# Two-layer transformer trunk with four attention variants and a gated FFN

A Trainium2 kernel in Tile, and a series of changes to it. Each change is traced through the code, then its result is given.

The kernel keeps the activations of 256 positions transposed in `x_all` and runs two layers of normalisation, four attention groups of four heads, an output projection and a gated FFN. Weights arrive as [128, 1024] blocks through sync-queue DMAs into "raw" buffers; ScalarE and VectorE split each block into `hi` and `lo` float32r halves, and TensorE accumulates three products per block in PSUM slots tagged "mm" or "at", four of each. Evacuations, attention steps and forget-gate work are Python generators in the queues `evacs`, `background` and `spare`; `tick()` advances each queue by one step after every weight block. `tc.manual_schedule()` keeps the written order on each engine, and Tile adds the semaphores for data and for slot reuse.

## The inputs

The reference program's inputs, by name, type and shape:

~~~text
x: float32 [1, 256, 2048]
w_in: float32 [2, 2048, 6148]
b_fgate: float32 [2, 4]
w_out: float32 [2, 2048, 2048]
diff_lq1: float32 [2, 64]
diff_lk1: float32 [2, 64]
diff_lq2: float32 [2, 64]
diff_lk2: float32 [2, 64]
diff_subln: float32 [2, 128]
attn_norm: float32 [2, 2048]
w_gate: float32 [2, 2048, 5632]
w_up: float32 [2, 2048, 5632]
w_down: float32 [2, 5632, 2048]
ffn_norm: float32 [2, 2048]
final_norm: float32 [2048]
~~~

## The kernel

This version passes the check below.

~~~python
import math
from collections import deque
from contextlib import ExitStack
import numpy as np
import concourse.bass as bass
import concourse.tile as tile
from concourse import mybir
from concourse._compat import with_exitstack
F32 = mybir.dt.float32
F32R = mybir.dt.float32r
BF16 = mybir.dt.bfloat16
AF = mybir.ActivationFunctionType
ALU = mybir.AluOpType
AX = mybir.AxisListType.X
PSUM = bass.MemoryType.PSUM
P = 128
D = 2048
S = 256
DEPTH = 2
WARM = 9
NH = 4
HD = 128
GW = NH * HD
NJ = D // P
FFN = 5632
NF = FFN // P
GC = 512
NFC = FFN // GC
EPS = 1e-6
SUB_EPS = 1e-5
NEG = -3.0e38
ORDER = ("diff", "moba", "sb", "fox")
COL0 = {"fox": 0, "moba": 3 * GW + NH, "diff": 6 * GW + NH, "sb": 9 * GW + NH}
FG0 = 3 * GW
STATIONARY = {"fox": "q", "moba": "q", "diff": "q", "sb": "k"}
HEAD0 = {"fox": 0, "moba": 4, "diff": 8, "sb": 12}
def turned(n):
    return np.arange(n).reshape(n // GC, 4, 4, 32).transpose(0, 2, 1, 3).reshape(-1)
def columns(name, which):
    c0 = COL0[name] + "qkv".index(which) * GW
    order = np.arange(GW)
    if which != "v":
        order = order.reshape(NH, 4, 32).transpose(1, 0, 2).reshape(-1)
    return c0 + order
TABLES = {"moba": (0, 256), "diff": (1024, 128)}
C_ID = 1536
C_ONE = C_ID + P
C_U = C_ONE + P
C_SL = C_U + P
C_KEEP = C_SL + P
C_TRI = C_KEEP
C_NU = C_TRI + P
C_NONE = C_NU + P
C_MQ = C_NONE + P
C_MK = C_MQ + P
C_ALL = C_MK + P
def constants():
    c = np.zeros((P, C_ALL), np.float32)
    pos = np.arange(S, dtype=np.float32)
    for name, dim in (("moba", HD), ("diff", HD // 2)):
        inv = (1.0 / (np.float32(10000.0) ** (np.arange(0, dim, 2, dtype=np.float32) / np.float32(dim)))).astype(np.float32)
        ang = (pos[:, None] * inv[None, :]).astype(np.float32)
        at, n = TABLES[name]
        for m, f in enumerate((np.cos, np.sin)):
            tab = np.tile(f(ang).reshape(2, P, -1, 1, 32), (1, 1, 1, NH, 1)).reshape(2, P, n)
            c[:, at + 2 * n * m:at + 2 * n * m + 2 * n] = tab.transpose(1, 0, 2).reshape(P, 2 * n)
    i = np.arange(P)[:, None]
    j = np.arange(P)[None, :]
    for at, m in ((C_ID, i == j), (C_ONE, i == i + 0 * j), (C_U, i > j), (C_TRI, i <= j), (C_SL, i < j)):
        c[:, at:at + P] = m
    c[:, C_NU:C_NU + P] = -1.0 * (i >= j)
    c[:, C_NONE:C_NONE + P] = -1.0
    c[:, C_MQ:C_MQ + P] = np.where(j > i, NEG, 0.0)
    c[:, C_MK:C_MK + P] = np.where(j <= i, NEG, 0.0)
    return c
V_GA, V_GF, V_WF, V_SUB, V_B, V_LAM = 0, 16, 32, 96, 97, 104
V_LAYER = V_LAM + 4 * 64
V_ALL = DEPTH * V_LAYER
def lay_out(inp):
    pd, pf = turned(D), turned(FFN)
    x_t = np.ascontiguousarray(inp["x"][0].T[pd].reshape(NJ, P, S).transpose(1, 0, 2))
    vec = np.zeros((P, V_ALL), np.float32)
    blocks = np.empty((sum(n for _, _, n in plan()), P, 1024), np.float32)
    at = 0
    def put(w, rows, cols, wide):
        nonlocal at
        m = w[rows][:, cols] if not isinstance(cols, slice) else w[rows, cols]
        k = 1024 // wide
        nb = m.shape[0] // (k * P)
        blocks[at:at + nb] = m.reshape(nb, k, P, wide).transpose(0, 2, 1, 3).reshape(nb, P, 1024)
        at += nb
    for l in range(DEPTH):
        w_in, every = inp["w_in"][l][pd], slice(None)
        v = vec[:, l * V_LAYER:(l + 1) * V_LAYER]
        v[:, V_GA:V_GA + 16] = inp["attn_norm"][l][pd].reshape(16, P).T
        v[:, V_GF:V_GF + 16] = inp["ffn_norm"][l][pd].reshape(16, P).T
        v[:, V_WF:V_WF + 64] = w_in[:, FG0:FG0 + NH].reshape(16, P, NH).transpose(1, 0, 2).reshape(P, 64)
        v[:, V_SUB] = inp["diff_subln"][l]
        v[:, V_B:V_B + NH] = inp["b_fgate"][l]
        for n, name in enumerate(("diff_lq1", "diff_lk1", "diff_lq2", "diff_lk2")):
            v[:, V_LAM + 64 * n:V_LAM + 64 * (n + 1)] = inp[name][l]
        for kind, what, nb in plan():
            if what[0] != l:
                continue
            if kind == "in":
                put(w_in, every, columns(*what[1:]), GC)
            elif kind == "out":
                order = np.concatenate([HEAD0[g] * P + np.arange(GW) for g in ORDER])
                put(inp["w_out"][l], order[what[2] * 256:what[2] * 256 + 256], np.arange(what[1] * GC, what[1] * GC + GC), GC)
            elif kind == "ffn":
                c = slice(what[1] * GC, what[1] * GC + GC)
                for n, name in enumerate(("w_gate", "w_up")):
                    blocks[at:at + NJ, :, n * GC:n * GC + GC] = inp[name][l][:, c][pd].reshape(NJ, P, GC)
                at += NJ
            else:
                put(inp["w_down"][l], pf, slice(what[1] * GC, what[1] * GC + GC), GC)
    fin = np.ascontiguousarray(np.broadcast_to(inp["final_norm"], (P, D)))
    return {"x_t": x_t, "vec": vec, "w": blocks, "consts": constants(), "fin": fin}
OUT_ORDER = [(c, kb) for c in range(2) for kb in range(6)] + [(c, kb) for c in range(2) for kb in range(6, 8)]
OUT_ORDER += [(c, kb) for c in range(2, 4) for kb in range(8)]
def plan():
    out = []
    for l in range(DEPTH):
        for g in ORDER:
            out += [("in", (l, g, which), 8) for which in ("vqk" if g == ORDER[0] else "qkv")]
        out += [("out", (l, c, kb), 1) for c, kb in OUT_ORDER]
        out += [("ffn", (l, c), NJ) for c in range(NFC)]
        out += [("down", (l, c), NFC * 2) for c in range(4)]
    return out
@with_exitstack
def trunk(ctx: ExitStack, tc: tile.TileContext, x_t, vec, w, consts, fin, y):
    nc = tc.nc
    V, A, G, T = nc.vector, nc.scalar, nc.gpsimd, nc.tensor
    cp = ctx.enter_context(tc.tile_pool(name="cp", bufs=1))
    big = ctx.enter_context(tc.tile_pool(name="big", bufs=1))
    wp = ctx.enter_context(tc.tile_pool(name="wp", bufs=3))
    tp = ctx.enter_context(tc.tile_pool(name="tp", bufs=2))
    ps = ctx.enter_context(tc.tile_pool(name="ps", bufs=4, space=PSUM))
    dr = ctx.enter_context(tc.tile_pool(name="dr", bufs=2, space=bass.MemoryType.DRAM))
    ctx.enter_context(tc.manual_schedule())
    n_blocks = sum(n for _, _, n in plan())
    raws, halves = {}, {}
    RAW, SPLIT = 4, 3
    def load(b):
        raws[b] = wp.tile([P, 1024], F32, name=f"raw{b}", tag="raw", bufs=RAW)
        nc.sync.dma_start(raws[b], w[b])
    def split_parts(b, parts=1):
        raw = raws.pop(b)
        hi = wp.tile([P, 1024], F32R, name=f"hi{b}", tag="hi", bufs=SPLIT)
        lo = wp.tile([P, 1024], F32R, name=f"lo{b}", tag="lo", bufs=SPLIT)
        n = 1024 // parts
        for i in range(parts):
            c = slice(i * n, i * n + n)
            A.activation(hi[:, c], raw[:, c], AF.Copy)
            V.tensor_tensor(lo[:, c], raw[:, c], hi[:, c].bitcast(F32), op=ALU.subtract)
            yield
        halves[b] = (hi, lo)
    def split(b):
        for _ in split_parts(b):
            pass
    vecs = cp.tile([P, V_ALL], F32, name="vecs")
    x_all = big.tile([P, NJ, S], F32, name="x_all")
    xs = [x_all[:, j] for j in range(NJ)]
    con = cp.tile([P, C_KEEP], F32, name="con")
    con_in = big.tile([P, C_ALL - C_KEEP], F32, name="con_in", tag="t13")
    nc.scalar.dma_start(vecs[:, :V_GF], vec[:, :V_GF])
    beside = {b: [(x_all[:, 2 * b:2 * b + 2], x_t[:, 2 * b:2 * b + 2])] for b in range(1, NJ // 2)}
    for b, (to, of, c0, c1) in enumerate([(con, consts, C_ID, C_KEEP), (con, consts, 1024, C_ID), (con, consts, 0, 1024),
                                          (vecs, vec, V_GF, V_ALL)]):
        beside[NJ // 2 + b] = [(to[:, c0:c1], of[:, c0:c1])]
    beside[NJ // 2 + 4] = [(con_in, consts[:, C_KEEP:])]
    raws[0] = wp.tile([P, 1024], F32, name="raw0", tag="raw", bufs=RAW)
    for j in range(2):
        nc.sync.dma_start(xs[j], x_t[:, j])
        nc.sync.dma_start(raws[0][:, j * 512:j * 512 + 512], w[0][:, j * 512:j * 512 + 512])
    loaded, done_split = 1, 0
    def run_ahead(b):
        nonlocal loaded, done_split
        while done_split < min(b + SPLIT, n_blocks):
            while loaded < min(done_split + RAW, n_blocks):
                for to, of in beside.get(loaded, ()):
                    nc.sync.dma_start(to, of)
                load(loaded)
                loaded += 1
            if done_split < NJ // 2:
                parts = split_parts(done_split, 1 if done_split else 2)
                for j in range(2 * done_split, 2 * done_split + 2):
                    halves_of_x(j, vcol(0, V_GA + j))
                    next(parts, None)
                for _ in parts:
                    pass
            else:
                split(done_split)
            done_split += 1
    def cst(at, n=P):
        return con[:, at:at + n]
    ident = cst(C_ID)
    id_bf = cp.tile([P, P], BF16, name="id_bf")
    mq_bf = cp.tile([P, P], BF16, name="mq_bf")
    mk_bf = cp.tile([P, P], BF16, name="mk_bf")
    con_r = cp.tile([P, 4, P], F32R, name="con_r")
    tri_r, nu_r, none_r, one_r = (con_r[:, n] for n in range(4))
    def vcol(l, at, n=1):
        return vecs[:, l * V_LAYER + at:l * V_LAYER + at + n]
    evacs, background, spare = deque(), deque(), deque()
    def step(queue):
        if queue:
            try:
                next(queue[0])
            except StopIteration:
                queue.popleft()
                return step(queue)
    def tick():
        step(evacs)
        step(background)
        step(spare)
    def finish(steps):
        while True:
            try:
                next(steps)
            except StopIteration as e:
                return e.value
    def drain(queue):
        while queue:
            step(queue)
    xh = {}
    state = {}
    def new_norm():
        state["acc"] = tp.tile([P, S], F32, name="acc", tag="acc", bufs=1)
    def square_sum(j):
        if j == 0:
            A.activation(state["acc"], xs[0], AF.Square)
        else:
            sq = tp.tile([P, S], F32, name="sq", tag="sq")
            A.activation(sq, xs[j], AF.Square)
            G.tensor_tensor(state["acc"], state["acc"], sq, op=ALU.add)
    def halves_of_x(j, gain, E=V):
        xh[j] = big.tile([P, 2 * S], F32R, name=f"xh{j}", tag=f"xh{j}")
        A.activation(xh[j][:, :S], xs[j], AF.Copy, scale=gain)
        E.scalar_tensor_tensor(xh[j][:, S:], xs[j], gain, xh[j][:, :S].bitcast(F32), op0=ALU.mult, op1=ALU.subtract)
    def inv_sqrt(out, v, n):
        t = tp.tile([P, 2, 8], F32, name="isq", tag="isq")
        A.activation(t[:, 0, :n], v, AF.Ln)
        A.activation(t[:, 0, :n], t[:, 0, :n], AF.Exp, scale=-0.5)
        V.tensor_tensor(t[:, 1, :n], t[:, 0, :n], t[:, 0, :n], op=ALU.mult)
        V.tensor_tensor(t[:, 1, :n], t[:, 1, :n], v, op=ALU.mult)
        V.tensor_scalar(t[:, 1, :n], t[:, 1, :n], -0.5, 1.5, op0=ALU.mult, op1=ALU.add)
        V.tensor_tensor(out, t[:, 0, :n], t[:, 1, :n], op=ALU.mult)
    def norm_steps(tag="at"):
        acc = state["acc"]
        yield
        pst = ps.tile([P, 512], F32, name="pss", tag=tag)
        for t in range(2):
            T.matmul(pst[:, t:t + 1], acc[:, t * P:(t + 1) * P], cst(C_ONE, 1), start=t == 0, stop=t == 1)
        yield
        v = tp.tile([P, 2], F32, name="v", tag="nv")
        V.tensor_scalar(v, pst[:, :2], 1.0 / D, EPS, op0=ALU.mult, op1=ALU.add)
        rcol = tp.tile([P, 2], F32, name="rcol", tag="rcol")
        inv_sqrt(rcol, v, 2)
        state["rcol"] = rcol
    def attn_norm_steps(l):
        yield from norm_steps()
        rq = tp.tile([P, 2], F32, name="rq", tag="rq")
        V.tensor_scalar(rq, state["rcol"], HD ** -0.5, None, op0=ALU.mult)
        state["rq"] = rq
    block = 0
    def in_product():
        outs = [ps.tile([P, GC], F32, name=f"in{t}", tag="mm") for t in range(2)]
        for kb in range(8):
            rows_block(x_source, outs, kb, 8)
        return outs
    def x_source(k):
        while k not in xh:
            step(evacs)
        return xh[k]
    def rows_block(source, outs, kb, n_b):
        nonlocal block
        run_ahead(block)
        hi, lo = halves.pop(block)
        for kk in range(2):
            wh, wl = hi[:, kk * GC:(kk + 1) * GC], lo[:, kk * GC:(kk + 1) * GC]
            xk = source(2 * kb + kk)
            first, last = kb == 0 and kk == 0, kb == n_b - 1 and kk == 1
            for t in range(2):
                xhi, xlo = xk[:, t * P:(t + 1) * P], xk[:, S + t * P:S + (t + 1) * P]
                T.matmul(outs[t], xlo, wh, start=first, stop=False)
                T.matmul(outs[t], xhi, wl, start=False, stop=False)
                T.matmul(outs[t], xhi, wh, start=False, stop=last)
        block += 1
        tick()
    def gate_up_product(tag):
        nonlocal block
        outs = [[ps.tile([P, GC], F32, name=f"{n}{t}", tag=tag) for t in range(2)] for n in ("gate", "up")]
        for k in range(NJ):
            run_ahead(block)
            hi, lo = halves.pop(block)
            xk = x_source(k)
            for t in range(2):
                xhi, xlo = xk[:, t * P:(t + 1) * P], xk[:, S + t * P:S + (t + 1) * P]
                for st, wt, first, last in ((xlo, hi, k == 0, False), (xhi, lo, False, False), (xhi, hi, False, k == NJ - 1)):
                    for n in range(2):
                        T.matmul(outs[n][t], st, wt[:, n * GC:(n + 1) * GC], start=first, stop=last)
            block += 1
            tick()
        return outs
    def turn_steps(get, back=None):
        tr = tp.tile([P, 2, GC], F32, name="tr", tag="tr", bufs=1)
        for t in range(2):
            V.transpose(tr[:, t], get(t))
        yield
        mem = dr.tile([2, 4, 32, 4, P], F32, name="mem", tag="mem")
        nc.sync.dma_start(mem.rearrange("t i r g n -> (i r) t (g n)"), tr)
        yield
        yield
        if back is None:
            back = tp.tile([P, 8, 4, 32], F32, name="back", tag="back", bufs=1)
        for g in range(4):
            nc.sync.dma_start(back[32 * g:32 * g + 32].rearrange("r a k n -> r a (k n)"),
                              mem[:, :, :, g].rearrange("t i r n -> r (t i) n"))
        yield
        yield
        return back.rearrange("p a k n -> p k a n")
    heads = {}
    def tmp(n, shape, name, dtype=F32):
        return big.tile(shape, dtype, name=name, tag=f"t{n}")
    def q_or_k_steps(name, which, outs, to, ready):
        z = tp.tile([P, 2, GC], F32, name="z", tag="g", bufs=1)
        if name in TABLES:
            at, n = TABLES[name]
            halves_of = lambda a: a.rearrange("p (s h n) -> p s h n", h=2, n=n)
            ms = tp.tile([P, 2, GC], F32, name="ms", tag="tr", bufs=1)
            for m, out in enumerate((z, ms)):
                for t in range(2):
                    tab = con[:, at + (2 * m + t) * n:at + (2 * m + t) * n + n]
                    V.scalar_tensor_tensor(out[:, t].rearrange("p (s n) -> p s n", n=n),
                                           outs[t].rearrange("p (s n) -> p s n", n=n), state["rcol"][:, t:t + 1],
                                           tab[:, None, :].to_broadcast([P, GC // n, n]), op0=ALU.mult, op1=ALU.mult)
            yield
            zh, mh = (a.rearrange("p t (s h n) -> p (t s) h n", h=2, n=n) for a in (z, ms))
            V.tensor_tensor(zh[:, :, 0], zh[:, :, 0], mh[:, :, 1], op=ALU.subtract)
            V.tensor_tensor(zh[:, :, 1], zh[:, :, 1], mh[:, :, 0], op=ALU.add)
        else:
            r = state["rq" if which == "q" else "rcol"]
            for t in range(2):
                A.activation(z[:, t], outs[t], AF.Copy, scale=r[:, t:t + 1])
        yield
        if which == STATIONARY[name]:
            new = yield from turn_steps(lambda t: z[:, t])
            A.activation(to.rearrange("p h (a n) -> p h a n", n=32), new, AF.Copy)
            yield
        else:
            yield from turn_steps(lambda t: z[:, t], to.rearrange("p h s -> p (h s)").rearrange("p (a h n) -> p a h n", h=NH, n=32))
        ready[which] = True
    def softmax_steps(scores, scale, p0, p1, rs, pair_scale=None):
        s0, s1 = scores
        mx = tp.tile([P, 8], F32, name="mx", tag="mx")
        n = 4 // len(s0)
        for i, s in enumerate(s0):
            V.tensor_reduce(mx[:, n * i:n * i + n], s, axis=AX, op=ALU.max, negate=True)
        for i in range(2):
            V.tensor_reduce(mx[:, 4 + 2 * i:6 + 2 * i], s1[i], axis=AX, op=ALU.max, negate=True)
        if scale != 1.0:
            V.tensor_scalar(mx, mx, scale, None, op0=ALU.mult)
        yield
        sums = tp.tile([P, 8], F32, name="sums", tag="sums")
        for u in range(4):
            A.activation(p0[:, u], s0[u // n][:, u % n], AF.Exp, bias=mx[:, u:u + 1], scale=scale, accum_out=sums[:, u:u + 1])
        yield
        for u in range(4):
            A.activation(p1[:, u], s1[u // 2][:, u % 2], AF.Exp, bias=mx[:, 4 + u:5 + u], scale=scale,
                         accum_out=sums[:, 4 + u:5 + u])
        yield
        V.reciprocal(rs, sums)
    def transpose_steps(p0, p1, units, t0, t1):
        a = ps.tile([P, 2, S], F32, name="pta", tag="at")
        b = ps.tile([P, 2, P], F32, name="ptb", tag="at")
        for i, u in enumerate(units):
            T.transpose(a[:, i, :P], p0[:, u], ident)
            T.transpose(a[:, i, P:], p1[:, u, :P], ident)
            T.transpose(b[:, i], p1[:, u, P:], ident)
        yield
        A.activation(t0, a, AF.Copy)
        V.tensor_copy(t1, b)
        yield
    def new_mixed(name, hp):
        i = HEAD0[name] // 2 + hp
        return big.tile([P, 2, 2 * S], F32R, name=f"mix{i}", tag=f"m{i}")
    def mixed_done(name, hp, t):
        for c in range(2):
            heads[HEAD0[name] + 2 * hp + c] = t[:, c]
    def wait_for(ready):
        while "v" not in ready:
            yield
        return ready["v"]
    def pv_steps(name, t0, t1, ready):
        v = yield from wait_for(ready)
        outs = []
        for hp in range(2):
            o = ps.tile([P, 2, S], F32, name="po", tag="at")
            for i in range(2):
                h = 2 * hp + i
                T.matmul(o[:, i], v[:, 0, h * P:(h + 1) * P], t0[:, h], start=i == 0, stop=False)
                T.matmul(o[:, i, P:], v[:, 1, h * P:(h + 1) * P], t1[:, h], start=False, stop=i == 1)
            outs.append(o)
        yield
        for hp, o in enumerate(outs):
            m = new_mixed(name, hp)
            A.activation(m[:, :, :S], o, AF.Copy)
            V.tensor_tensor(m[:, :, S:], o, m[:, :, :S].bitcast(F32), op=ALU.subtract)
            mixed_done(name, hp, m)
        yield
    def gate_steps(l):
        for _ in range(50):
            yield
        acc = big.tile([P, NH, S], F32, name="gacc", tag="m0")
        wf = tp.tile([P, NJ, NH], F32, name="wf", tag="wf", bufs=1)
        V.tensor_tensor(wf, vcol(l, V_WF, 64).rearrange("p (j h) -> p j h", h=NH),
                        vcol(l, V_GA, 16)[:, :, None].to_broadcast([P, NJ, NH]), op=ALU.mult)
        yield
        for j in range(NJ):
            for i in range(2):
                h, g = i, 2 + i
                if j == 0:
                    V.tensor_scalar(acc[:, h], xs[j], wf[:, j, h:h + 1], None, op0=ALU.mult)
                    G.tensor_scalar(acc[:, g], xs[j], wf[:, j, g:g + 1], None, op0=ALU.mult)
                else:
                    V.scalar_tensor_tensor(acc[:, h], xs[j], wf[:, j, h:h + 1], acc[:, h], op0=ALU.mult, op1=ALU.add)
                    t = tp.tile([P, S], F32, name="gt", tag="gt", bufs=1)
                    G.tensor_scalar(t, xs[j], wf[:, j, g:g + 1], None, op0=ALU.mult)
                    G.tensor_tensor(acc[:, g], acc[:, g], t, op=ALU.add)
                yield
        state["gate", l] = yield from gate_end_steps(l, acc)
    def gate_end_steps(l, acc):
        pf = ps.tile([P, 2, 256], F32, name="pf", tag="at")
        for t in range(2):
            for h in range(NH):
                T.matmul(pf[:, t, h:h + 1], acc[:, h, t * P:(t + 1) * P], cst(C_ONE, 1), start=t == 0 and h == 0,
                         stop=t == 1 and h == NH - 1)
        yield
        f = tp.tile([P, 2, NH], F32, name="f", tag="f", bufs=1)
        e = tp.tile([P, 2, NH], F32, name="e", tag="e", bufs=1)
        for t in range(2):
            V.scalar_tensor_tensor(f[:, t], pf[:, t, :NH], state["rcol"][:, t:t + 1], vcol(l, V_B, NH),
                                   op0=ALU.mult, op1=ALU.add)
        A.activation(e, f, AF.Abs)
        A.activation(e, e, AF.Exp, scale=-1.0)
        A.activation(e, e, AF.Ln, bias=1.0)
        yield
        ls = tp.tile([P, 2, NH], F32, name="ls", tag="ls", bufs=1)
        V.scalar_tensor_tensor(ls, f, 0.0, e, op0=ALU.min, op1=ALU.subtract)
        hi = tp.tile([P, 2, NH], F32R, name="ls_hi", tag="ls_hi", bufs=1)
        V.tensor_copy(hi, ls)
        V.tensor_tensor(ls, ls, hi.bitcast(F32), op=ALU.subtract)
        return hi.bitcast(F32), ls
    def fox_steps(l, q, k, ready):
        while ("gate", l) not in state:
            yield
        ls = state["gate", l]
        p0, p1 = tmp(7, [P, 4, P], "p0"), tmp(6, [P, 4, S], "p1")
        t0, t1 = tmp(10, [P, 4, S], "t0"), tmp(11, [P, 4, P], "t1")
        d0 = tmp(12, [P, 2, NH, P], "d0", F32R)
        d1 = [tmp(t, [P, NH, S], f"d1{t}", F32R) for t in (13, 8)]
        for i in range(2):
            for h in range(NH):
                V.tensor_scalar(d0[:, i, h], cst(C_U), ls[i][:, 0, h:h + 1], None, op0=ALU.mult)
                V.tensor_scalar(d1[i][:, h], cst(C_ONE, S), ls[i][:, 1, h:h + 1], None, op0=ALU.mult)
            yield
        s0 = ps.tile([P, NH, P], F32, name="s0", tag="at")
        for h in range(NH):
            T.matmul(s0[:, h], q[:, h, :P], k[:, h, :4], start=h == 0, stop=False)
        for i in range(2):
            T.matmul(s0, tri_r, d0[:, i], start=False, stop=False)
        for h in range(NH):
            T.matmul(s0[:, h], id_bf, mq_bf, start=False, stop=h == NH - 1)
        yield
        s1 = []
        for n in range(2):
            s = ps.tile([P, 2, S], F32, name=f"s1{n}", tag="at")
            of = slice(2 * n, 2 * n + 2)
            for c in range(2):
                T.matmul(s[:, c], q[:, 2 * n + c, P:], k[:, 2 * n + c], start=c == 0, stop=False)
            for i in range(2):
                T.matmul(s[:, :, :P], one_r, d0[:, i, of], start=False, stop=False)
                T.matmul(s, tri_r, d1[i][:, of], start=False, stop=False)
            for c in range(2):
                T.matmul(s[:, c, P:], id_bf, mq_bf, start=False, stop=c == 1)
            s1.append(s)
            yield
        rs = tp.tile([P, 8], F32, name="rs", tag="rs")
        yield from softmax_steps(([s0], s1), 1.0, p0, p1, rs)
        yield from finish_softmax("fox", p0, p1, rs, t0, t1, ready)
    def finish_softmax(name, p0, p1, rs, t0, t1, ready):
        for u in range(4):
            V.tensor_scalar(p0[:, u], p0[:, u], rs[:, u:u + 1], None, op0=ALU.mult)
            V.tensor_scalar(p1[:, u], p1[:, u], rs[:, 4 + u:5 + u], None, op0=ALU.mult)
        yield
        for hp in range(2):
            yield from transpose_steps(p0, p1, (2 * hp, 2 * hp + 1), t0[:, 2 * hp:2 * hp + 2], t1[:, 2 * hp:2 * hp + 2])
        yield from pv_steps(name, t0, t1, ready)
    def moba_steps(l, q, k, ready):
        p0, p1 = tmp(7, [P, 4, P], "p0"), tmp(6, [P, 4, S], "p1")
        t0, t1 = tmp(10, [P, 4, S], "t0"), tmp(11, [P, 4, P], "t1")
        scores = yield from score_steps([(q[:, h], k[:, h]) for h in range(NH)], 1)
        rs = tp.tile([P, 8], F32, name="rs", tag="rs")
        yield from softmax_steps(scores, HD ** -0.5, p0, p1, rs)
        yield from finish_softmax("moba", p0, p1, rs, t0, t1, ready)
    def score_steps(units, banks):
        n = 4 // banks
        s0 = [ps.tile([P, n, P], F32, name=f"s0{i}", tag="at") for i in range(banks)]
        for c in range(n):
            for i in range(banks):
                qu, ku = units[n * i + c]
                T.matmul(s0[i][:, c], qu[:, :P], ku[:, :4], start=c == 0, stop=False)
        for c in range(n):
            for i in range(banks):
                T.matmul(s0[i][:, c], id_bf, mq_bf, start=False, stop=c == n - 1)
        yield
        s1 = [ps.tile([P, 2, S], F32, name=f"s1{i}", tag="at") for i in range(2)]
        for c in range(2):
            for i in range(2):
                qu, ku = units[2 * i + c]
                T.matmul(s1[i][:, c], qu[:, P:], ku, start=c == 0, stop=False)
        for c in range(2):
            for i in range(2):
                T.matmul(s1[i][:, c, P:], id_bf, mq_bf, start=False, stop=c == 1)
        yield
        return s0, s1
    def diff_steps(l, q, k, ready):
        t0, t1 = tmp(10, [P, 4, S], "t0"), tmp(11, [P, 4, P], "t1")
        nlam = state["nlam", l]
        for hp in range(2):
            p0, p1 = tmp(7 + 2 * hp, [P, 4, P], f"p0{hp}"), tmp(6 + 2 * hp, [P, 4, S], f"p1{hp}")
            units = [(q[s * 64:(s + 1) * 64, h], k[s * 64:(s + 1) * 64, h]) for s in range(2) for h in (2 * hp, 2 * hp + 1)]
            scores = yield from score_steps(units, 2)
            rs = tp.tile([P, 8], F32, name="rs", tag="rs")
            yield from softmax_steps(scores, (HD // 2) ** -0.5, p0, p1, rs)
            second = rs.rearrange("p (t s h) -> p t s h", t=2, s=2)[:, :, 1]
            V.tensor_scalar(second, second, nlam, None, op0=ALU.mult)
            for i in range(2):
                for pt, o in ((p0, 0), (p1, 4)):
                    V.tensor_scalar(pt[:, i], pt[:, i], rs[:, o + i:o + i + 1], None, op0=ALU.mult)
                    V.scalar_tensor_tensor(pt[:, i], pt[:, 2 + i], rs[:, o + 2 + i:o + 3 + i], pt[:, i],
                                           op0=ALU.mult, op1=ALU.add)
            yield
            yield
            yield from transpose_steps(p0, p1, (0, 1), t0[:, 2 * hp:2 * hp + 2], t1[:, 2 * hp:2 * hp + 2])
        v = yield from wait_for(ready)
        os_ = tmp(12, [P, 2, NH, P], "os")
        sq = tmp(13, [P, 2, NH, P], "osq")
        ss = tp.tile([P, 2, NH], F32, name="ss", tag="ss")
        po = []
        for t in range(2):
            o = ps.tile([P, NH, P], F32, name=f"on{t}", tag="at")
            for h in range(NH):
                vh = [v[:, c, h * P:(h + 1) * P] for c in range(2)]
                T.matmul(o[:, h], t0[:, h, t * P:(t + 1) * P], vh[0], start=h == 0, stop=t == 0 and h == NH - 1)
                if t:
                    T.matmul(o[:, h], t1[:, h], vh[1], start=False, stop=h == NH - 1)
            po.append(o)
        yield
        for t in range(2):
            A.activation(sq[:, t], po[t], AF.Square)
            V.tensor_reduce(ss[:, t], sq[:, t], axis=AX, op=ALU.add)
        yield
        V.tensor_scalar(ss, ss, 1.0 / HD, SUB_EPS, op0=ALU.mult, op1=ALU.add)
        ro = tp.tile([P, 2, NH], F32, name="ro", tag="ro")
        inv_sqrt(ro.rearrange("p t h -> p (t h)"), ss.rearrange("p t h -> p (t h)"), 8)
        yield
        for t in range(2):
            V.tensor_tensor(os_[:, t], po[t], ro[:, t, :, None].to_broadcast([P, NH, P]), op=ALU.mult)
        yield
        gs = state["gsub", l]
        for hp in range(2):
            o = ps.tile([P, 2, S], F32, name="ot", tag="at")
            for i in range(2):
                for t in range(2):
                    T.transpose(o[:, i, t * P:(t + 1) * P], os_[:, t, 2 * hp + i], ident)
            m = new_mixed("diff", hp)
            yield
            A.activation(m[:, :, :S], o, AF.Copy, scale=gs)
            V.scalar_tensor_tensor(m[:, :, S:], o, gs, m[:, :, :S].bitcast(F32), op0=ALU.mult, op1=ALU.subtract)
            mixed_done("diff", hp, m)
            yield
    def sb_steps(l, q, k, ready):
        e0, e1 = tmp(6, [P, 4, S], "e0"), tmp(7, [P, 4, P], "e1")
        n0, n1 = tmp(8, [P, 4, S], "n0"), tmp(9, [P, 4, P], "n1")
        t0, t1 = tmp(10, [P, 4, S], "t0"), tmp(11, [P, 4, P], "t1")
        z0 = []
        for i in range(2):
            z = ps.tile([P, 2, S], F32, name=f"z{i}", tag="at")
            for c in range(2):
                h = 2 * i + c
                T.matmul(z[:, c], k[:, h, :P], q[:, h], start=c == 0, stop=c == 1)
            z0.append(z)
        z1 = ps.tile([P, 4, P], F32, name="z1", tag="at")
        for h in range(NH):
            T.matmul(z1[:, h], k[:, h, P:], q[:, h, 4:], start=h == 0, stop=h == NH - 1)
        yield
        for i in range(2):
            A.activation(e0[:, 2 * i:2 * i + 2], z0[i], AF.Abs)
        A.activation(e1, z1, AF.Abs)
        yield
        A.activation(e0, e0, AF.Exp, scale=-1.0)
        A.activation(e1, e1, AF.Exp, scale=-1.0)
        yield
        A.activation(e0, e0, AF.Ln, bias=1.0)
        A.activation(e1, e1, AF.Ln, bias=1.0)
        yield
        for i in range(2):
            V.scalar_tensor_tensor(n0[:, 2 * i:2 * i + 2], z0[i], 0.0, e0[:, 2 * i:2 * i + 2], op0=ALU.max, op1=ALU.add)
        V.scalar_tensor_tensor(n1, z1, 0.0, e1, op0=ALU.max, op1=ALU.add)
        strict = cst(C_SL)[:, None, :].to_broadcast([P, NH, P])
        V.tensor_tensor(n0[:, :, :P], n0[:, :, :P], strict, op=ALU.mult)
        V.tensor_tensor(n1, n1, strict, op=ALU.mult)
        yield
        h0, h1 = tmp(12, [P, 4, S], "h0", F32R), tmp(13, [P, 4, P], "h1", F32R)
        l0, l1 = tmp(6, [P, 4, S], "l0", F32R), tmp(7, [P, 4, P], "l1", F32R)
        for hi, lo, full in ((h0, l0, n0), (h1, l1, n1)):
            A.activation(hi, full, AF.Copy)
            V.tensor_tensor(lo, full, hi.bitcast(F32), op=ALU.subtract)
        yield
        yield
        for i in range(2):
            of = slice(2 * i, 2 * i + 2)
            for a, b in ((h0, h1), (l0, l1)):
                T.matmul(z0[i], nu_r, a[:, of], start=False, stop=False, skip_group_check=True)
                T.matmul(z0[i][:, :, P:], none_r, b[:, of], start=False, stop=False, skip_group_check=True)
            for c in range(2):
                T.matmul(z0[i][:, c, :P], id_bf, mk_bf, start=False, stop=c == 1, skip_group_check=True)
        for b in (h1, l1):
            T.matmul(z1, nu_r, b, start=False, stop=False, skip_group_check=True)
        for h in range(NH):
            T.matmul(z1[:, h], id_bf, mk_bf, start=False, stop=h == NH - 1, skip_group_check=True)
        yield
        for i in range(2):
            A.activation(t0[:, 2 * i:2 * i + 2], z0[i], AF.Exp)
        A.activation(t1, z1, AF.Exp)
        yield
        yield from pv_steps("sb", t0, t1, ready)
    STEPS = {"fox": fox_steps, "moba": moba_steps, "diff": diff_steps, "sb": sb_steps}
    def setup_steps():
        while loaded < 16:
            yield
        V.tensor_copy(id_bf, ident)
        V.tensor_copy(mq_bf, con_in[:, C_MQ - C_KEEP:C_MQ - C_KEEP + P])
        V.tensor_copy(mk_bf, con_in[:, C_MK - C_KEEP:C_MK - C_KEEP + P])
        A.activation(con_r[:, :3], con_in[:, :3 * P].rearrange("p (n c) -> p n c", n=3), AF.Copy)
        A.activation(one_r, cst(C_ONE), AF.Copy)
        yield
        e = tp.tile([P, DEPTH, 2], F32, name="le", tag="le", bufs=1)
        for l in range(DEPTH):
            lv = vcol(l, V_LAM, 256).rearrange("p (a b d) -> p a b d", a=2, b=2)
            pr = tp.tile([P, 2, 64], F32, name="pr", tag="pr", bufs=1)
            V.tensor_tensor(pr, lv[:, :, 0], lv[:, :, 1], op=ALU.mult)
            V.tensor_reduce(e[:, l], pr, axis=AX, op=ALU.add)
        yield
        A.activation(e, e, AF.Exp)
        yield
        for l in range(DEPTH):
            init = 0.8 - 0.6 * math.exp(-0.3 * l)
            nl = cp.tile([P, 1], F32, name=f"nlam{l}")
            V.tensor_tensor(nl, e[:, l, 1:2], e[:, l, 0:1], op=ALU.subtract)
            V.tensor_scalar(nl, nl, -init, None, op0=ALU.add)
            state["nlam", l] = nl
            gs = cp.tile([P, 1], F32, name=f"gsub{l}")
            V.tensor_scalar(gs, vcol(l, V_SUB), 1.0 - init, None, op0=ALU.mult)
            state["gsub", l] = gs
        yield
    def first_squares():
        for j in range(NJ):
            square_sum(j)
            if j % 2:
                yield
    def attention(l):
        if l == 0:
            evacs.append(first_squares())
        evacs.append(attn_norm_steps(l))
        for n, name in enumerate(ORDER):
            at = 3 * (n % 2)
            qk = {which: tmp(at + i, [P, NH, S], which) for i, which in enumerate("qk")}
            vt = tmp(at + 2, [P, 2, GW], "v")
            ready = {}
            def v_part():
                outs = in_product()
                if n:
                    drain(evacs)
                evacs.append(v_steps(vt, outs, ready))
                if n:
                    drain(evacs)
            def pairs():
                for which in "qk":
                    evacs.append(q_or_k_steps(name, which, in_product(), qk[which], ready))
            if n == 0:
                if l == 0:
                    background.append(setup_steps())
                spare.append(gate_steps(l))
                v_part()
                pairs()
                background.append(group_steps(l, name, qk, ready))
            else:
                pairs()
                background.append(group_steps(l, name, qk, ready))
                v_part()
    def v_steps(vt, outs, ready):
        for t in range(2):
            A.activation(vt[:, t], outs[t], AF.Copy, scale=state["rcol"][:, t:t + 1])
        ready["v"] = vt
        yield
    def by_heads(name, which, a):
        if which == STATIONARY[name]:
            return a
        return a.rearrange("p h s -> p (h s)").rearrange("p (a h n) -> p h a n", h=NH, n=32)
    def group_steps(l, name, qk, ready):
        while "q" not in ready or "k" not in ready:
            yield
        yield from STEPS[name](l, *(by_heads(name, which, qk[which]) for which in "qk"), ready)
    def add_turned(n, outs, gain):
        new = yield from turn_steps(lambda t: outs[t])
        of = x_all[:, 4 * n:4 * n + 4].rearrange("p k (a n) -> p k a n", n=32)
        V.tensor_tensor(of, of, new, op=ALU.add)
        for j in range(4 * n, 4 * n + 4):
            halves_of_x(j, gain(j))
            square_sum(j)
            if j % 2:
                yield
    def row(n):
        return x_all[:, 4 * n:4 * n + 4].rearrange("p k s -> p (k s)").rearrange("p (t c) -> p t c", t=2)
    def row_steps(n):
        c = tp.tile([P, 8, 4, 32], F32, name="c", tag="back", bufs=1)
        A.activation(c, x_all[:, 4 * n:4 * n + 4].rearrange("p k (a n) -> p a k n", n=32), AF.Copy)
        yield
        tr = tp.tile([P, 8, P], F32, name="trb", tag="tr", bufs=1)
        for t in range(2):
            V.transpose(tr[:, 4 * t:4 * t + 4].rearrange("p a n -> p (a n)"),
                        c[:, 4 * t:4 * t + 4].rearrange("p a k n -> p (a k n)"))
        yield
        mem = dr.tile([8, 32, 4, P], F32, name="memb", tag="mem")
        for g in range(4):
            nc.sync.dma_start(mem[:, :, g].rearrange("a c n -> c a n"), tr[32 * g:32 * g + 32])
        yield
        yield
        nc.sync.dma_start(row(n), mem.rearrange("(t i) c g n -> (i c) t (g n)", t=2))
        yield
    def out_projection(l):
        order = [HEAD0[g] + h for g in ORDER for h in range(NH)]
        new_norm()
        xh.clear()
        def source(k):
            if order[k] not in heads:
                drain(background)
            return heads[order[k]]
        outs = {}
        for n, kb in OUT_ORDER:
            if kb == 0:
                outs[n] = [ps.tile([P, GC], F32, name=f"po{t}", tag="mm") for t in range(2)]
            rows_block(source, outs[n], kb, 8)
            if kb == 7:
                evacs.append(add_turned(n, outs[n], lambda j: vcol(l, V_GF + j)))
        heads.clear()
    def ffn(l):
        act = {}
        def act_steps(c, gates, ups):
            g = tp.tile([P, 2, GC], F32, name="g", tag="g", bufs=1)
            for t in range(2):
                r = state["rcol"][:, t:t + 1]
                A.activation(g[:, t], gates[t], AF.Silu, scale=r)
                V.scalar_tensor_tensor(g[:, t], ups[t], r, g[:, t], op0=ALU.mult, op1=ALU.mult)
            yield
            new = yield from turn_steps(lambda t: g[:, t])
            for i in range(2):
                n = 2 * c + i
                a = big.tile([P, 2, 2 * S], F32R, name=f"act{n}", tag=f"m{n}" if n < 8 else f"t{n - 8}")
                ah, al = (a[:, :, h * S:(h + 1) * S].rearrange("p k (a n) -> p k a n", n=32) for h in range(2))
                A.activation(ah, new[:, 2 * i:2 * i + 2], AF.Copy)
                V.tensor_tensor(al, new[:, 2 * i:2 * i + 2], ah.bitcast(F32), op=ALU.subtract)
                for k in range(2):
                    act[2 * n + k] = a[:, k]
                yield
        def source(k):
            while k not in act:
                step(evacs)
            return act[k]
        last = l + 1 == DEPTH
        evacs.append(norm_steps("mm"))
        for c in range(NFC):
            evacs.append(act_steps(c, *gate_up_product(("at", "mm")[c % 2])))
            if last and 2 <= c < 6:
                evacs.append(row_steps(c - 2))
        new_norm()
        xh.clear()
        ssq = tp.tile([P, 2, 4], F32, name="ssq", tag="isq")
        gains = {}
        for n in range(4):
            outs = [ps.tile([P, GC], F32, name=f"po{t}", tag="mm") for t in range(2)]
            for kb in range(NF // 2):
                rows_block(source, outs, kb, NF // 2)
                if last and kb == 4:
                    gains[n] = big.tile([P, GC], F32, name=f"fin{n}", tag=f"xh{n}")
                    nc.sync.dma_start(gains[n], fin[:, n * GC:n * GC + GC])
            if not last:
                evacs.append(add_turned(n, outs, lambda j: vcol(l + 1, V_GA + j)))
            elif n < 3:
                evacs.append(last_steps(n, outs, ssq, gains[n]))
        if last:
            final_norm(outs, ssq, gains[3])
    def last_steps(n, outs, ssq, gain):
        x = row(n)
        for t in range(2):
            V.tensor_tensor(x[:, t], x[:, t], outs[t], op=ALU.add)
        yield
        junk = tp.tile([P, 2, GC], F32, name="junk", tag="tr", bufs=1)
        for t in range(2):
            A.activation(junk[:, t], x[:, t], AF.Square, accum_out=ssq[:, t, n:n + 1])
        yield
        V.tensor_tensor(x, x, gain[:, None, :].to_broadcast([P, 2, GC]), op=ALU.mult)
        if n == 2:
            A.activation(tp.tile([P, 1], F32, name="pre", tag="pre", bufs=1), cst(C_ONE, 1), AF.Sqrt)
        yield
    def final_norm(outs, ssq, gain):
        drain(evacs)
        x = row(3)
        junk = tp.tile([P, 2, GC], F32, name="junk", tag="tr", bufs=1)
        for t in range(2):
            V.tensor_tensor(x[:, t], x[:, t], outs[t], op=ALU.add)
            A.activation(junk[:, t], x[:, t], AF.Square, accum_out=ssq[:, t, 3:4])
        end = tp.tile([P, 2, GC], F32, name="end", tag="g", bufs=1)
        V.tensor_tensor(end[:, 0], x[:, 0], gain, op=ALU.mult)
        v = tp.tile([P, 2], F32, name="v", tag="nv")
        V.tensor_reduce(v, ssq, axis=AX, op=ALU.add)
        V.tensor_scalar(v, v, 1.0 / D, EPS, op0=ALU.mult, op1=ALU.add)
        r = tp.tile([P, 2, 2], F32, name="rf", tag="rf", bufs=1)
        A.activation(r[:, 0], v, AF.Sqrt)
        V.reciprocal(r[:, 0], r[:, 0])
        V.tensor_tensor(r[:, 1], r[:, 0], r[:, 0], op=ALU.mult)
        V.scalar_tensor_tensor(r[:, 1], r[:, 1], -0.5, v, op0=ALU.mult, op1=ALU.mult)
        V.scalar_tensor_tensor(r[:, 0], r[:, 1], 1.5, r[:, 0], op0=ALU.add, op1=ALU.mult)
        for n in range(4):
            x = row(n) if n < 3 else end
            for t in range(2):
                to = y[:, t, n * GC:n * GC + GC]
                if n == 3 and t == 1:
                    V.scalar_tensor_tensor(end[:, t], row(3)[:, t], r[:, 0, t:t + 1], gain, op0=ALU.mult, op1=ALU.mult)
                    nc.sync.dma_start(to, x[:, t])
                elif t == 0 or n == 3:
                    V.tensor_scalar(x[:, t], x[:, t], r[:, 0, t:t + 1], None, op0=ALU.mult)
                    nc.sync.dma_start(to, x[:, t])
                else:
                    A.activation(x[:, t], x[:, t], AF.Copy, scale=r[:, 0, t:t + 1])
                    nc.scalar.dma_start(to, x[:, t])
    zero = tp.tile([P, 2 * S], BF16, name="zero", tag="g", bufs=1)
    pre = tp.tile([P, 1], F32, name="pre", tag="pre", bufs=1)
    G.memset(pre, 0.0)
    A.activation(pre, pre, AF.Copy)
    V.memset(zero, 0.0)
    pz = ps.tile([P, 2 * S], F32, name="pz", tag="at")
    for n in range(WARM):
        T.matmul(pz, zero[:, :P], zero, start=n == 0, stop=n == WARM - 1)
    new_norm()
    for l in range(DEPTH):
        attention(l)
        out_projection(l)
        ffn(l)
def kernel(**inputs):
    import concourse.bacc as bacc
    from concourse.bass_utils import run_bass_kernel_spmd
    nc = bacc.Bacc("TRN2", target_bir_lowering=False, num_devices=1)
    arrays = lay_out({k: np.asarray(v) for k, v in inputs.items()})
    args = [nc.dram_tensor(n, a.shape, F32, kind="ExternalInput").ap() for n, a in arrays.items()]
    y = nc.dram_tensor("y", (P, 2, D), F32, kind="ExternalOutput").ap()
    with tile.TileContext(nc) as tc:
        trunk(tc, *args, y)
    r = run_bass_kernel_spmd(nc, [arrays], core_ids=[0])
    out = np.ascontiguousarray(r.results[0]["y"].transpose(1, 0, 2).reshape(S, D))
    return out[None]
~~~

## The check

Each version is built for the chip and then run in the instruction-level simulator with its race detector on. The run must end, and the outputs must be finite and agree with the reference within bounds. A version can fail by a data race (a PSUM bank conflict among them), a semaphore race, a deadlock, NaN or inf, wrong values, a read of memory that it has not written, or a refusal by the build. The simulator fills memory that was never written with NaN and refuses most reads of bytes that still belong to an earlier tile. Tile gives a tile its slot at its first write; tiles of one tag take their slots in the order in which the code first writes them, while other ready work may be reordered; a deadlock over slots is found when the kernel is built.

## Change 1, to the kernel above

~~~diff
--- before.py
+++ after.py
@@ -104,6 +104,8 @@
                 continue
             if kind == "in":
                 put(w_in, every, columns(*what[1:]), GC)
+            elif kind == "first":
+                put(w_in, slice(what[3] * 256, what[3] * 256 + 256), columns(*what[1:3]), GC)
             elif kind == "out":
                 order = np.concatenate([HEAD0[g] * P + np.arange(GW) for g in ORDER])
                 put(inp["w_out"][l], order[what[2] * 256:what[2] * 256 + 256], np.arange(what[1] * GC, what[1] * GC + GC), GC)
@@ -122,7 +124,10 @@
     out = []
     for l in range(DEPTH):
         for g in ORDER:
-            out += [("in", (l, g, which), 8) for which in ("vqk" if g == ORDER[0] else "qkv")]
+            if g == ORDER[0]:
+                out += [("first", (l, g, which, kb), 1) for kb in range(8) for which in "vqk"]
+            else:
+                out += [("in", (l, g, which), 8) for which in "qkv"]
         out += [("out", (l, c, kb), 1) for c, kb in OUT_ORDER]
         out += [("ffn", (l, c), NJ) for c in range(NFC)]
         out += [("down", (l, c), NFC * 2) for c in range(4)]
@@ -140,7 +145,7 @@
     ctx.enter_context(tc.manual_schedule())
     n_blocks = sum(n for _, _, n in plan())
     raws, halves = {}, {}
-    RAW, SPLIT = 4, 3
+    RAW, SPLIT = 5, 3
     def load(b):
         raws[b] = wp.tile([P, 1024], F32, name=f"raw{b}", tag="raw", bufs=RAW)
         nc.sync.dma_start(raws[b], w[b])
@@ -164,11 +169,11 @@
     con = cp.tile([P, C_KEEP], F32, name="con")
     con_in = big.tile([P, C_ALL - C_KEEP], F32, name="con_in", tag="t13")
     nc.scalar.dma_start(vecs[:, :V_GF], vec[:, :V_GF])
-    beside = {b: [(x_all[:, 2 * b:2 * b + 2], x_t[:, 2 * b:2 * b + 2])] for b in range(1, NJ // 2)}
+    beside = {3 * p: [(x_all[:, 2 * p:2 * p + 2], x_t[:, 2 * p:2 * p + 2])] for p in range(1, NJ // 2)}
     for b, (to, of, c0, c1) in enumerate([(con, consts, C_ID, C_KEEP), (con, consts, 1024, C_ID), (con, consts, 0, 1024),
                                           (vecs, vec, V_GF, V_ALL)]):
-        beside[NJ // 2 + b] = [(to[:, c0:c1], of[:, c0:c1])]
-    beside[NJ // 2 + 4] = [(con_in, consts[:, C_KEEP:])]
+        beside[4 + 3 * b] = [(to[:, c0:c1], of[:, c0:c1])]
+    beside[16] = [(con_in, consts[:, C_KEEP:])]
     raws[0] = wp.tile([P, 1024], F32, name="raw0", tag="raw", bufs=RAW)
     for j in range(2):
         nc.sync.dma_start(xs[j], x_t[:, j])
@@ -182,9 +187,10 @@
                     nc.sync.dma_start(to, of)
                 load(loaded)
                 loaded += 1
-            if done_split < NJ // 2:
+            if done_split < 3 * NJ // 2 and done_split % 3 == 0:
                 parts = split_parts(done_split, 1 if done_split else 2)
-                for j in range(2 * done_split, 2 * done_split + 2):
+                p = 2 * done_split // 3
+                for j in range(p, p + 2):
                     halves_of_x(j, vcol(0, V_GA + j))
                     next(parts, None)
                 for _ in parts:
@@ -639,7 +645,7 @@
         yield from pv_steps("sb", t0, t1, ready)
     STEPS = {"fox": fox_steps, "moba": moba_steps, "diff": diff_steps, "sb": sb_steps}
     def setup_steps():
-        while loaded < 16:
+        while loaded < 20:
             yield
         V.tensor_copy(id_bf, ident)
         V.tensor_copy(mq_bf, con_in[:, C_MQ - C_KEEP:C_MQ - C_KEEP + P])
@@ -670,7 +676,8 @@
         for j in range(NJ):
             square_sum(j)
             if j % 2:
-                yield
+                for _ in range(3):
+                    yield
     def attention(l):
         if l == 0:
             evacs.append(first_squares())
@@ -694,8 +701,16 @@
                 if l == 0:
                     background.append(setup_steps())
                 spare.append(gate_steps(l))
-                v_part()
-                pairs()
+                outs = {which: [ps.tile([P, GC], F32, name=f"in{t}", tag="at" if which == "k" else "mm") for t in range(2)]
+                        for which in "vqk"}
+                for kb in range(8):
+                    for which in "vqk":
+                        rows_block(x_source, outs[which], kb, 8)
+                drain(evacs)
+                evacs.append(v_steps(vt, outs["v"], ready))
+                step(evacs)
+                for which in "qk":
+                    evacs.append(q_or_k_steps(name, which, outs[which], qk[which], ready))
                 background.append(group_steps(l, name, qk, ready))
             else:
                 pairs()
~~~

The first group of each layer now interleaves its v, q and k weight blocks, with k accumulated in "at" slots, an explicit drain(evacs) before v_steps, x_t loads spread over every third block, and RAW raised to 5. Two things are to be checked: whether SBUF holds five "raw" buffers beside every other tile, and whether the v accumulators are read before the next group's in_product writes their "mm" slots.

Per partition, `cp` holds `con` at 8 KiB, `vecs` at 2880 bytes, `con_r` at 2 KiB and small tiles, 13.7 KiB in all. `big` holds `x_all` at 16 KiB, sixteen `xh` tags of 2 KiB and the 22 tags `m0` to `m7` and `t0` to `t13`, which the `act` tiles size to 4 KiB: 136 KiB. With `RAW, SPLIT = 5, 3`, `wp` holds 5 + 3 + 3 buffers of 4 KiB: 44 KiB. In `tp`, `tr`, `back` and `g` take 4 KiB each, `sq` 2 KiB, `acc` and `gt` 1 KiB each: 16 KiB before its small tags. The sum is 209.7 KiB. The Trainium skill, page "SBUF — State Buffer", gives about 208 KiB as usable, so `tp`, the last SBUF pool, has no room.

After the 24 interleaved blocks, `drain(evacs)` emits the `pst` matmuls and `rcol` in layer 0 (in layer 1 the ticks have already emitted them), and `step(evacs)` emits the two activations of `v_steps`. Both precede `pairs()`, whose first matmul is the next writer of v's "mm" slots. That place holds, but the pools do not fit.

Verdict: the build refuses it.

Result: the version was refused by the build.

~~~text
ValueError: Not enough space for pool "tp" with 17.59375 kb per partition, max_allocated=0 in MemoryType.SB. There was 14.15625 kb per partition left
  Pool allocated at kernel.py:142
  line 886, in kernel: trunk(tc, *args, y)
~~~

## Change 2, to the kernel above

~~~diff
--- before.py
+++ after.py
@@ -104,6 +104,8 @@
                 continue
             if kind == "in":
                 put(w_in, every, columns(*what[1:]), GC)
+            elif kind == "first":
+                put(w_in, slice(what[3] * 256, what[3] * 256 + 256), columns(*what[1:3]), GC)
             elif kind == "out":
                 order = np.concatenate([HEAD0[g] * P + np.arange(GW) for g in ORDER])
                 put(inp["w_out"][l], order[what[2] * 256:what[2] * 256 + 256], np.arange(what[1] * GC, what[1] * GC + GC), GC)
@@ -122,7 +124,10 @@
     out = []
     for l in range(DEPTH):
         for g in ORDER:
-            out += [("in", (l, g, which), 8) for which in ("vqk" if g == ORDER[0] else "qkv")]
+            if g == ORDER[0]:
+                out += [("first", (l, g, which, kb), 1) for kb in range(8) for which in "vqk"]
+            else:
+                out += [("in", (l, g, which), 8) for which in "qkv"]
         out += [("out", (l, c, kb), 1) for c, kb in OUT_ORDER]
         out += [("ffn", (l, c), NJ) for c in range(NFC)]
         out += [("down", (l, c), NFC * 2) for c in range(4)]
@@ -164,11 +169,11 @@
     con = cp.tile([P, C_KEEP], F32, name="con")
     con_in = big.tile([P, C_ALL - C_KEEP], F32, name="con_in", tag="t13")
     nc.scalar.dma_start(vecs[:, :V_GF], vec[:, :V_GF])
-    beside = {b: [(x_all[:, 2 * b:2 * b + 2], x_t[:, 2 * b:2 * b + 2])] for b in range(1, NJ // 2)}
+    beside = {3 * p: [(x_all[:, 2 * p:2 * p + 2], x_t[:, 2 * p:2 * p + 2])] for p in range(1, NJ // 2)}
     for b, (to, of, c0, c1) in enumerate([(con, consts, C_ID, C_KEEP), (con, consts, 1024, C_ID), (con, consts, 0, 1024),
                                           (vecs, vec, V_GF, V_ALL)]):
-        beside[NJ // 2 + b] = [(to[:, c0:c1], of[:, c0:c1])]
-    beside[NJ // 2 + 4] = [(con_in, consts[:, C_KEEP:])]
+        beside[4 + 3 * b] = [(to[:, c0:c1], of[:, c0:c1])]
+    beside[16] = [(con_in, consts[:, C_KEEP:])]
     raws[0] = wp.tile([P, 1024], F32, name="raw0", tag="raw", bufs=RAW)
     for j in range(2):
         nc.sync.dma_start(xs[j], x_t[:, j])
@@ -182,9 +187,10 @@
                     nc.sync.dma_start(to, of)
                 load(loaded)
                 loaded += 1
-            if done_split < NJ // 2:
+            if done_split < 3 * NJ // 2 and done_split % 3 == 0:
                 parts = split_parts(done_split, 1 if done_split else 2)
-                for j in range(2 * done_split, 2 * done_split + 2):
+                p = 2 * done_split // 3
+                for j in range(p, p + 2):
                     halves_of_x(j, vcol(0, V_GA + j))
                     next(parts, None)
                 for _ in parts:
@@ -639,7 +645,7 @@
         yield from pv_steps("sb", t0, t1, ready)
     STEPS = {"fox": fox_steps, "moba": moba_steps, "diff": diff_steps, "sb": sb_steps}
     def setup_steps():
-        while loaded < 16:
+        while loaded < 20:
             yield
         V.tensor_copy(id_bf, ident)
         V.tensor_copy(mq_bf, con_in[:, C_MQ - C_KEEP:C_MQ - C_KEEP + P])
@@ -669,8 +675,9 @@
     def first_squares():
         for j in range(NJ):
             square_sum(j)
-            if j % 2:
-                yield
+            if j % 2 and j + 1 < NJ:
+                for _ in range(3):
+                    yield
     def attention(l):
         if l == 0:
             evacs.append(first_squares())
@@ -694,8 +701,14 @@
                 if l == 0:
                     background.append(setup_steps())
                 spare.append(gate_steps(l))
-                v_part()
-                pairs()
+                outs = {which: [ps.tile([P, GC], F32, name=f"in{t}", tag="at" if which == "k" else "mm") for t in range(2)]
+                        for which in "vqk"}
+                for kb in range(8):
+                    for which in "vqk":
+                        rows_block(x_source, outs[which], kb, 8)
+                evacs.append(v_steps(vt, outs["v"], ready))
+                for which in "qk":
+                    evacs.append(q_or_k_steps(name, which, outs[which], qk[which], ready))
                 background.append(group_steps(l, name, qk, ready))
             else:
                 pairs()
~~~

The first group of each layer consumes v, q and k weight blocks interleaved by kb, with k accumulated in "at" slots, and x_t loads, splits and first_squares are respaced to match. Two things are to be checked: whether plan, lay_out and rows_block agree on block order, and whether v_steps can read its accumulators without depending on matmuls that wait for those "mm" slots.

`plan` lists kb from 0 to 7 and, inside it, `"vqk"`, one block per entry. `lay_out` gives `put` 256 rows from `what[3] * 256` and `columns(*what[1:3])`; with `k` = 2, `nb` is 1, and half kk holds rows kb * 256 + kk * 128 onward. `rows_block` multiplies that half by `source(2 * kb + kk)` and adds 1 to `block`, in a loop of the same nesting. All 24 calls meet their own block.

Each call ends in one `tick()`. In layer 0 `first_squares` yields 7 × 3 = 21 times. Tick 22 emits its last pair and enters the norm, tick 23 emits the `pst` matmuls, tick 24 writes `rcol`. In layer 1 `add_turned` and the norm end within ten ticks.

Block 24, the next group's first, waits for v's "mm" slot, and `v_steps` is emitted in that block's tick. Its inputs, v's sums and `rcol`, come from instructions emitted before block 24. The new split ahead of it on ScalarE is block 26's, whose slots block 23 frees. The activations run and release the slots.

Verdict: it passes the check.

Result: the version passed the check.

## Change 3, on top of change 2

~~~diff
--- before.py
+++ after.py
@@ -675,7 +675,7 @@
     def first_squares():
         for j in range(NJ):
             square_sum(j)
-            if j % 2 and j + 1 < NJ:
+            if j % 2:
                 for _ in range(3):
                     yield
     def attention(l):
~~~

first_squares now yields three times after its last pair of squares as well, so attn_norm_steps begins later relative to the interleaved first group. Two things are to be checked: whether the pst matmul and v_steps can complete without waiting on next-group matmuls that need v's "mm" slots, and whether the splits into hi and lo emitted before v_steps can obtain their slots.

`first_squares` now yields 8 × 3 = 24 times, one per `tick()` of the 24 interleaved blocks, so the loop ends before `attn_norm_steps` begins, and `v_steps` queues behind it. The next group's `in_product` then emits block 24. The `pst` matmuls follow block 25; `rcol` and `v_steps` follow block 26.

All four "mm" slots belong to v's and q's accumulators, so block 24's first matmul waits for a slot of v. That slot is freed by `v_steps`, which scales by `rcol`, which needs `pst`, whose matmuls stand behind block 24 on TensorE. `tc.manual_schedule()` keeps the written order, and the Trainium skill, page "PSUM — Partial Sum Buffer", states that matmuls start and complete in program order. The circle is closed.

The three "hi" slots hold blocks 24, 25 and 26, none consumed. `run_ahead(25)` splits block 27, which needs block 24's slot, and on ScalarE, a strict FIFO, `v_steps` stands behind that split: a second circle. With block 27 unsplit, the four "raw" slots stay with blocks 27 to 30, and the next load stalls too.

Verdict: it deadlocks.

Result: the version deadlocked.

~~~text
DeadlockException: Deadlock detected!
Tile in0_695 (needed by I-703, InstMatmult from kernel.py::292) is waiting for a slot of tag 'mm' of pool 'ps' (bufs=4); all of that tag's slots are held by in0_107, in0_109, in1_108, in1_110.
Tile hi27_717 (needed by I-719, InstActivation from kernel.py::159) is waiting for a slot of tag 'hi' of pool 'wp' (bufs=3); all of that tag's slots are held by hi24_658, hi25_676, hi26_699.
Tile raw31_736 (needed by I-737, InstDMACopy from kernel.py::151) is waiting for a slot of tag 'raw' of pool 'wp' (bufs=4); all of that tag's slots are held by raw27_656, raw28_674, raw29_697, raw30_715.
If the tiles on a line above must be live at the same time, raise bufs= for their tag or give some of them another tag.
  line 883, in kernel: with tile.TileContext(nc) as tc:
~~~

## Change 4, to the kernel above

~~~diff
--- before.py
+++ after.py
@@ -246,6 +246,15 @@
         V.tensor_tensor(t[:, 1, :n], t[:, 1, :n], v, op=ALU.mult)
         V.tensor_scalar(t[:, 1, :n], t[:, 1, :n], -0.5, 1.5, op0=ALU.mult, op1=ALU.add)
         V.tensor_tensor(out, t[:, 0, :n], t[:, 1, :n], op=ALU.mult)
+    def diag_product(cols):
+        diag = tp.tile([P, 2, P], F32, name="diag", tag="g", bufs=1)
+        for t in range(2):
+            V.tensor_scalar(diag[:, t], ident, cols[:, t:t + 1], None, op0=ALU.mult)
+        yield
+        pbc = ps.tile([P, 512], F32, name="pbc", tag="at")
+        for t in range(2):
+            T.matmul(pbc[:, t * P:(t + 1) * P], cst(C_ONE), diag[:, t], start=t == 0, stop=t == 1)
+        return pbc
     def norm_steps(tag="at"):
         acc = state["acc"]
         yield
@@ -309,16 +318,14 @@
             V.transpose(tr[:, t], get(t))
         yield
         mem = dr.tile([2, 4, 32, 4, P], F32, name="mem", tag="mem")
-        nc.sync.dma_start(mem.rearrange("t i r g n -> (i r) t (g n)"), tr)
-        yield
-        yield
+        G.dma_start(mem.rearrange("t i r g n -> (i r) t (g n)"), tr)
         if back is None:
             back = tp.tile([P, 8, 4, 32], F32, name="back", tag="back", bufs=1)
         for g in range(4):
-            nc.sync.dma_start(back[32 * g:32 * g + 32].rearrange("r a k n -> r a (k n)"),
-                              mem[:, :, :, g].rearrange("t i r n -> r (t i) n"))
-        yield
-        yield
+            G.dma_start(back[32 * g:32 * g + 32].rearrange("r a k n -> r a (k n)"),
+                        mem[:, :, :, g].rearrange("t i r n -> r (t i) n"))
+        for _ in range(3):
+            yield
         return back.rearrange("p a k n -> p k a n")
     heads = {}
     def tmp(n, shape, name, dtype=F32):
@@ -736,10 +743,8 @@
         yield
         mem = dr.tile([8, 32, 4, P], F32, name="memb", tag="mem")
         for g in range(4):
-            nc.sync.dma_start(mem[:, :, g].rearrange("a c n -> c a n"), tr[32 * g:32 * g + 32])
-        yield
-        yield
-        nc.sync.dma_start(row(n), mem.rearrange("(t i) c g n -> (i c) t (g n)", t=2))
+            G.dma_start(mem[:, :, g].rearrange("a c n -> c a n"), tr[32 * g:32 * g + 32])
+        G.dma_start(row(n), mem.rearrange("(t i) c g n -> (i c) t (g n)", t=2))
         yield
     def out_projection(l):
         order = [HEAD0[g] + h for g in ORDER for h in range(NH)]
~~~

The DRAM-bounce DMAs in turn_steps and row_steps move from the sync queue to the gpsimd queue with fewer yields between them, and a generator diag_product is added. Two things are to be checked: whether each DMA reading mem waits until all writes of mem have landed, and whether gpsimd instructions queued behind these DMAs form no cycle with the work that frees tr and back.

In `turn_steps` one `G.dma_start` writes `mem` and four read it; in `row_steps` four write slices `mem[:, :, g]` and one reads the whole. `mem` is a tile of pool `dr`, so each read waits for every write that it overlaps: one completion in the first case, four in the second. The Trainium skill, page "DMA: Bandwidth & Descriptors", says that a shared queue does not order two DMAs and that the full completion count does; that count is the wait used. Yields only place emission, so one fewer in `turn_steps` and two fewer in `row_steps` remove no ordering.

The gpsimd queue also carries the adds of `square_sum` and the products of `gate_steps`. `tr` and `back` have `bufs=1`, but their users run in `evacs`, whose generators finish one after another, or after its drain. The last reader of either tile is emitted before the next writer. Likewise the add that frees an `sq` slot is emitted right after its producer. Every wait of this queue, and every wait for its work, points to an earlier instruction, so no cycle runs through it. `diag_product` is never called.

Verdict: it passes the check.

Result: the version passed the check.

## Change 5, on top of change 2

~~~diff
--- before.py
+++ after.py
@@ -169,11 +169,11 @@
     con = cp.tile([P, C_KEEP], F32, name="con")
     con_in = big.tile([P, C_ALL - C_KEEP], F32, name="con_in", tag="t13")
     nc.scalar.dma_start(vecs[:, :V_GF], vec[:, :V_GF])
-    beside = {3 * p: [(x_all[:, 2 * p:2 * p + 2], x_t[:, 2 * p:2 * p + 2])] for p in range(1, NJ // 2)}
+    beside = {b: [(x_all[:, 2 * b:2 * b + 2], x_t[:, 2 * b:2 * b + 2])] for b in range(1, NJ // 2)}
     for b, (to, of, c0, c1) in enumerate([(con, consts, C_ID, C_KEEP), (con, consts, 1024, C_ID), (con, consts, 0, 1024),
                                           (vecs, vec, V_GF, V_ALL)]):
-        beside[4 + 3 * b] = [(to[:, c0:c1], of[:, c0:c1])]
-    beside[16] = [(con_in, consts[:, C_KEEP:])]
+        beside[NJ // 2 + b] = [(to[:, c0:c1], of[:, c0:c1])]
+    beside[NJ // 2 + 4] = [(con_in, consts[:, C_KEEP:])]
     raws[0] = wp.tile([P, 1024], F32, name="raw0", tag="raw", bufs=RAW)
     for j in range(2):
         nc.sync.dma_start(xs[j], x_t[:, j])
@@ -187,10 +187,9 @@
                     nc.sync.dma_start(to, of)
                 load(loaded)
                 loaded += 1
-            if done_split < 3 * NJ // 2 and done_split % 3 == 0:
+            if done_split < NJ // 2:
                 parts = split_parts(done_split, 1 if done_split else 2)
-                p = 2 * done_split // 3
-                for j in range(p, p + 2):
+                for j in range(2 * done_split, 2 * done_split + 2):
                     halves_of_x(j, vcol(0, V_GA + j))
                     next(parts, None)
                 for _ in parts:
@@ -706,7 +705,9 @@
                 for kb in range(8):
                     for which in "vqk":
                         rows_block(x_source, outs[which], kb, 8)
+                drain(evacs)
                 evacs.append(v_steps(vt, outs["v"], ready))
+                step(evacs)
                 for which in "qk":
                     evacs.append(q_or_k_steps(name, which, outs[which], qk[which], ready))
                 background.append(group_steps(l, name, qk, ready))
~~~

The x_t, constant and vector loads and halves_of_x return to one step per early block, and the interleaved first group now drains evacs and steps v_steps before queuing q_or_k_steps. Two things are to be checked: whether each xs pair and con_in is loaded before square_sum, halves_of_x or setup_steps reads it, and whether v's "mm" slots are read before the next in_product writes them.

`beside` joins x pair b to load b for b = 1 to 7, the parts of `con` and `vecs` to loads 8 to 11, and `con_in` to load 12; pair 0 is loaded before. In `run_ahead`, iteration d first loads through block d + 3 and then, for d below 8, calls `halves_of_x` on pair d. `square_sum` reaches pair m in tick 3m + 1, after block 3m, when blocks through 3m + 5 have been requested. `setup_steps` holds back until `loaded` is 20, past 12. Every load is emitted before its readers, and Tile makes the readers wait for the data.

The loop makes 24 ticks. `first_squares` yields 21 times; ticks 22, 23 and 24 emit its last pair, the `pst` matmuls and `rcol`, so `drain(evacs)` finds nothing left. In layer 1 the pending `add_turned` and the norm need ten ticks. `step(evacs)` then emits the two activations that read v's accumulators, before `pairs()` calls `in_product`. Their inputs, block 21's matmuls and `rcol`, are already emitted. The next writer of v's "mm" slots waits for reads that do not wait for it.

Verdict: it passes the check.

Result: the version passed the check.

## Change 6, on top of change 2

~~~diff
--- before.py
+++ after.py
@@ -145,7 +145,7 @@
     ctx.enter_context(tc.manual_schedule())
     n_blocks = sum(n for _, _, n in plan())
     raws, halves = {}, {}
-    RAW, SPLIT = 4, 3
+    RAW, SPLIT = 5, 3
     def load(b):
         raws[b] = wp.tile([P, 1024], F32, name=f"raw{b}", tag="raw", bufs=RAW)
         nc.sync.dma_start(raws[b], w[b])
@@ -675,7 +675,7 @@
     def first_squares():
         for j in range(NJ):
             square_sum(j)
-            if j % 2 and j + 1 < NJ:
+            if j % 2:
                 for _ in range(3):
                     yield
     def attention(l):
~~~

RAW rises from 4 to 5, and first_squares yields three times after every pair of squares, the last included. Two things are to be checked: whether SBUF holds a fifth "raw" buffer beside all other tiles, and whether the pst matmul and v_steps can complete without waiting on next-group matmuls that need v's "mm" slots.

`wp` now holds five "raw", three "hi" and three "lo" buffers of 1024 floats, 44 KiB per partition. `big` needs 16 KiB for `x_all`, 32 for the `xh` tags and 88 for the 22 tags that `act` sizes to 4 KiB: 136 KiB. `cp` needs 13.7 KiB. That is 193.7 KiB of about 208 usable, which leaves 14.3 KiB. In `tp`, `tr`, `back` and `g` alone take 12 KiB, and `sq`, `acc` and `gt` take 4 more. `tp` does not fit.

`first_squares` yields 24 times in 24 ticks, so the `pst` matmuls are emitted behind the next group's block 24. That block waits for a "mm" slot of v, freed by `v_steps`, which needs `rcol` and so `pst`. This is a second fault, a deadlock over slots that a fifth "raw" buffer leaves as it is.

The pools are entered on the `ctx` of `trunk` and are given their space when `trunk` returns. Slots are scheduled only on leaving `with tile.TileContext(nc) as tc:`, so the missing space is met first.

Verdict: the build refuses it.

Result: the version was refused by the build.

~~~text
ValueError: Not enough space for pool "tp" with 17.59375 kb per partition, max_allocated=0 in MemoryType.SB. There was 14.15625 kb per partition left
  Pool allocated at kernel.py:142
  line 884, in kernel: trunk(tc, *args, y)
~~~

## Change 7, on top of change 2

~~~diff
--- before.py
+++ after.py
@@ -124,10 +124,7 @@
     out = []
     for l in range(DEPTH):
         for g in ORDER:
-            if g == ORDER[0]:
-                out += [("first", (l, g, which, kb), 1) for kb in range(8) for which in "vqk"]
-            else:
-                out += [("in", (l, g, which), 8) for which in "qkv"]
+            out += [("in", (l, g, which), 8) for which in ("vqk" if g == ORDER[0] else "qkv")]
         out += [("out", (l, c, kb), 1) for c, kb in OUT_ORDER]
         out += [("ffn", (l, c), NJ) for c in range(NFC)]
         out += [("down", (l, c), NFC * 2) for c in range(4)]
@@ -706,7 +703,9 @@
                 for kb in range(8):
                     for which in "vqk":
                         rows_block(x_source, outs[which], kb, 8)
+                drain(evacs)
                 evacs.append(v_steps(vt, outs["v"], ready))
+                step(evacs)
                 for which in "qk":
                     evacs.append(q_or_k_steps(name, which, outs[which], qk[which], ready))
                 background.append(group_steps(l, name, qk, ready))
~~~

plan again lists each layer's first group as "in" entries of eight blocks for v, q and k in turn, while attention keeps its loop over kb and "vqk" and gains drain(evacs) and step(evacs) around v_steps. Two things are to be checked: whether each rows_block call receives the weight block of its own which and kb, and whether rcol is written before v_steps reads it.

`plan` lists the first group as `("in", (l, g, which), 8)` for v, q and k, so `put` lays down blocks 0 to 7 for v, 8 to 15 for q and 16 to 23 for k. `attention` still calls `rows_block` with kb outside and `"vqk"` inside, and `rows_block` takes blocks by the running counter `block`. Call i wants matrix i % 3 at kb = i // 3, but receives matrix i // 8 at kb = i % 8. The two agree only for i = 0 and i = 23. Call 1, for instance, adds rows 256 to 511 of v's weights, multiplied by x rows 0 to 255, into q's accumulator. Both layers sum 22 of 24 wrong products.

After the loop's 24 ticks, `first_squares` has used 21 yields and ticks 22 to 24 have emitted its last pair, the `pst` matmuls and `rcol`; `drain(evacs)` stands before `v_steps` besides. `rcol` is written in time and every count and shape fits, so the kernel runs to its end with finite but false q, k and v.

Verdict: it gives wrong values.

Result: the version gave wrong values.

~~~text
output 0 (1, 256, 2048): relative error 1.370e+00 (under 2e-2 is asked for); farthest at (0, 122, 495): -10.293203353881836 for 8.28503704071045
~~~
